# A change to a kernel

A Trainium2 kernel in Tile for eight cores. Each change is traced through the code before it is run; then its result is given, and at the end why.

## The inputs

From the reference program:

~~~python
D_MODEL = 2048
BATCH = 1
SEQ = 256
DEPTH = 1
CHUNK = 64
EPS = 1e-6
SSM_D_INNER = 2048
SSM_HEAD_DIM = 64
SSM_HEADS = SSM_D_INNER // SSM_HEAD_DIM
SSM_GROUPS = 4
SSM_HEADS_PER_GROUP = SSM_HEADS // SSM_GROUPS
SSM_STATE = 128
SSM_CONV = 4
SSD_CHUNK = 64
SSM_CONV_DIM = SSM_D_INNER + 2 * SSM_GROUPS * SSM_STATE
ATTN_HEADS = 16
ATTN_HEAD_DIM = 128
ATTN_D = ATTN_HEADS * ATTN_HEAD_DIM
IDX_HEADS = 16
IDX_HEAD_DIM = 64
TOPK_MAX = 256
ATTN_SCALE = ATTN_HEAD_DIM ** -0.5
IDX_SCALE = (IDX_HEAD_DIM ** -0.5) * (IDX_HEADS ** -0.5)
N_BRANCHES = 2
IN_SPLITS = (
    SSM_D_INNER,
    SSM_CONV_DIM,
    SSM_HEADS,
    ATTN_D,
    ATTN_D,
    ATTN_D,
    ATTN_D,
    IDX_HEADS * IDX_HEAD_DIM,
    IDX_HEAD_DIM,
    IDX_HEADS,
    N_BRANCHES * D_MODEL,
)
D_IN = sum(IN_SPLITS)
BRANCH_IN = SSM_D_INNER + ATTN_D
kernel_name = "hybrid_ssd_dsa_gated_block"
_drawn_inputs = setup_float32
def setup_float32(seed: int = 0) -> dict:
    key = jax.random.key(0)
    ks = jax.random.split(key, 14)
    f32 = jnp.float32
    x = jax.random.normal(ks[0], (BATCH, SEQ, D_MODEL), f32)
    w_in = jax.random.normal(ks[1], (DEPTH, D_MODEL, D_IN), f32) * D_MODEL ** -0.5
    conv_w = jax.random.normal(ks[2], (DEPTH, SSM_CONV, SSM_CONV_DIM), f32) * SSM_CONV ** -0.5
    conv_b = jax.random.normal(ks[3], (DEPTH, SSM_CONV_DIM), f32) * 0.02
    dt0 = jnp.exp(jax.random.uniform(ks[4], (DEPTH, SSM_HEADS), f32, np.log(1e-3), np.log(1e-1)))
    dt_bias = dt0 + jnp.log(-jnp.expm1(-dt0))
    a_log = jnp.log(jax.random.uniform(ks[5], (DEPTH, SSM_HEADS), f32, 1.0, 16.0))
    d_skip = 1.0 + 0.1 * jax.random.normal(ks[6], (DEPTH, SSM_HEADS), f32)
    gn_m = 1.0 + 0.02 * jax.random.normal(ks[7], (DEPTH, SSM_D_INNER), f32)
    gate_bias = 0.02 * jax.random.normal(ks[8], (DEPTH, N_BRANCHES * D_MODEL), f32)
    w_branch = jax.random.normal(ks[9], (DEPTH, BRANCH_IN, D_MODEL), f32) * (BRANCH_IN // N_BRANCHES) ** -0.5
    w_out = jax.random.normal(ks[10], (DEPTH, D_MODEL, D_MODEL), f32) * D_MODEL ** -0.5
    norm_in = 1.0 + 0.02 * jax.random.normal(ks[11], (DEPTH, D_MODEL), f32)
    norm_final = 1.0 + 0.02 * jax.random.normal(ks[12], (D_MODEL,), f32)
    return {"x": x, "w_in": w_in, "conv_w": conv_w, "conv_b": conv_b, "dt_bias": dt_bias,
            "a_log": a_log, "d_skip": d_skip, "gn_m": gn_m, "gate_bias": gate_bias,
            "w_branch": w_branch, "w_out": w_out, "norm_in": norm_in, "norm_final": norm_final}
def setup_float32(seed=0):
    import zlib
    import numpy as np
    out = dict(_drawn_inputs(seed))
    spreads = {}
    factors = {'conv_b': 13.696,
     'gn_m': 85.09,
     'gate_bias': 8.0,
     'norm_in': 3.484,
     'norm_final': 24.634,
     'd_skip': 49.142}
    for name, (base, spread) in spreads.items():
        noise = np.random.default_rng([zlib.crc32(name.encode()), seed]).standard_normal(out[name].shape)
        drawn = base * np.exp(spread * noise) if base else spread * noise
        out[name] = __import__('jax').numpy.asarray(drawn.astype(out[name].dtype))
    for name, factor in factors.items():
        out[name] = (out[name] * factor).astype(out[name].dtype)
    return out
def setup_inputs():
    return {k: jnp.asarray(v).astype(jnp.bfloat16) for k, v in setup_float32(0).items()}
~~~

## The kernel

This version passes the check below.

~~~python
from contextlib import ExitStack
import numpy as np
import ml_dtypes
from concourse import mybir, bass
from concourse.masks import make_identity
BF = mybir.dt.bfloat16
F32 = mybir.dt.float32
ALU = mybir.AluOpType
ACT = mybir.ActivationFunctionType
AX = mybir.AxisListType
GROUPS = [list(range(8))]
NEG = -1e30
ATTN_SCALE = 128 ** -0.5
SHARD = ("core_a", "core_b", "hbm")
C_Z, C_X, C_B, C_C, C_DT = 0, 2048, 4096, 4608, 5120
C_Q, C_K, C_V, C_GA = 5152, 7200, 9248, 11296
C_QI, C_KI, C_GM, C_GB = 13344, 14368, 14448, 16496
def input_shard_spec():
    return {
        "x": (None, None, SHARD),
        "norm_in": (None, SHARD),
        "w_branch": (None, None, SHARD),
        "w_out": (None, None, SHARD),
        "gn_m": (None, SHARD),
        "dt_bias": (None, SHARD),
        "a_log": (None, SHARD),
        "d_skip": (None, SHARD),
        "norm_final": (SHARD,),
    }
def _constants():
    parts = {}
    parts["r512"] = np.full((128, 1), 1 / 512)
    s, t = np.arange(128)[:, None], np.arange(128)[None, :]
    parts["tri"] = np.where(t < s, 0.0, 1.0)
    parts["negm"] = np.where(t < s, NEG, 0.0)
    parts["delta"] = np.zeros((128, 24))
    parts["delta"][np.arange(96), np.arange(96) % 24] = 1
    selh = np.zeros((128, 4, 128))
    for h in range(4):
        for base in (0, 4, 8):
            selh[base + h, h, :] = 1
    parts["selh"] = selh.reshape(128, 512)
    er = np.zeros((128, 4, 4, 24))
    for i in range(4):
        hh, g = divmod(i, 2)
        for r in range(4):
            er[2 * (4 * g + r) + hh, i, r, :] = 1
    parts["er"] = er.reshape(128, 384)
    offs, o = {}, 0
    for k, v in parts.items():
        offs[k] = (o, v.shape[1])
        o += v.shape[1]
    return np.concatenate(list(parts.values()), axis=1).astype(ml_dtypes.bfloat16), offs
def _visible():
    rows = []
    for r in range(8):
        for t in list(range(64 + 8 * r, 72 + 8 * r)) + list(range(128 + 16 * r, 144 + 16 * r)):
            rows.append(np.where(np.arange(256) < (t // 64 + 1) * 64, 0.0, NEG))
    return np.stack(rows).astype(ml_dtypes.bfloat16)
def kernel(tc, ins, outs):
    nc = tc.nc
    x, w_in = ins["x"], ins["w_in"]
    const_np, off = _constants()
    const_d = nc.inline_tensor(const_np, name="consts")
    vis_d = nc.inline_tensor(_visible(), name="vis")
    with ExitStack() as es:
        P = es.enter_context(tc.sbuf_pool(name="sb", bufs=1))
        W = es.enter_context(tc.sbuf_pool(name="wk", bufs=2))
        W8 = es.enter_context(tc.sbuf_pool(name="w8", bufs=9))
        PS = es.enter_context(tc.psum_pool(name="ps", bufs=6))
        PT = es.enter_context(tc.psum_pool(name="pt", bufs=2))
        def ps_tile(shape):
            return PS.tile([128, 512], F32, name="mm")[: shape[0], : shape[1]]
        def tpose(out_dtype):
            t = PT.tile([128, 512], F32, name="tp")[:]
            return t.bitcast(BF) if out_dtype == BF else t
        def w8():
            return W8.tile([128, 16, 256], BF, name="w8")
        qown = P.tile([128, 8, 24], BF, name="qown")
        bcA = P.tile([128, 8, 256], BF, name="bcA")
        bias0 = P.tile([128, 128], BF, name="bias0")
        bias1 = P.tile([128, 256], BF, name="bias1")
        ssall = P.tile([128, 8, 2], F32, name="ssall")
        ymA = [P.tile([128, 8, 256], BF, name=f"ymA{j}") for j in range(2)]
        yaA = P.tile([128, 8, 512], BF, name="yaA")
        mgA = [[P.tile([128, 8, 128], BF, name=f"mgA{t}{c}") for c in range(2)] for t in range(2)]
        finA = [P.tile([128, 8, 256], BF, name=f"finA{t}") for t in range(2)]
        xTs = [P.tile([128, 8, 256], BF, name=f"xT{j}") for j in range(2)]
        ssX = P.tile([128, 9, 2], F32, name="ssX")
        ssE = [P.tile([128, 17], F32, name=f"ssE{t}") for t in range(2)]
        ssA = [s[:, 0:16].rearrange("p (r o) -> p r o", o=2) for s in ssE]
        t1 = P.tile([128, 2, 2, 128], F32, name="t1")
        wrm = t1[:].rearrange("p a b c -> p (a b c)").bitcast(BF)[:, 0:512]
        nc.vector.memset(wrm, 0.0)
        ident = P.tile([128, 128], BF, name="ident")
        make_identity(nc, ident[:])
        ident = ident[:]
        nc.vector.memset(ssX[:, 8, :], 1e-6)
        for s in ssE:
            nc.vector.memset(s[:, 16:17], 1e-6)
        nc.vector.memset(bias0[0:64, 0:64], 0.0)
        nc.vector.memset(bias0[0:64, 64:128], NEG)
        wM = P.tile([128, 16, 112], BF, name="wM")
        shared = [*xTs, ssX, wM, qown, bcA, bias0, bias1, ssall, *ymA, yaA, *mgA[0], *mgA[1], *finA, *ssE]
        cc = es.enter_context(tc.collective(replica_groups=GROUPS, shared_outs=[s[:] for s in shared], sems=21))
        es.enter_context(tc.manual_schedule())
        def gather(k, *pairs, **pat):
            pat = pat or {"repeat": "R p f -> S p R f"}
            inc = sum(cc.remote_dma_broadcast_einops(dst, src, remote_sem=cc.sems[k], **pat) for dst, src in pairs)
            cc.wait_inc(cc.sems[k], inc, acquire=[dst for dst, _ in pairs])
        pw = PT.tile([128, 512], F32, name="tp")
        def warm_up(n):
            for _ in range(n):
                nc.tensor.matmul(pw[:], lhsT=wrm[:, 0:128], rhs=wrm, start=True, stop=True)
        xres = P.tile([128, 2, 256], BF, name="xres")
        gcol = P.tile([128, 2], BF, name="gcol")
        cst = P.tile([128, const_np.shape[1]], BF, name="cst")
        nc.scalar.dma_start(out=xres[:], in_=x[0].rearrange("(t p) d -> p t d", p=128))
        with nc.allow_non_contiguous_dma(reason="per-channel scalars"):
            nc.scalar.dma_start(out=gcol[:], in_=ins["norm_in"][0].rearrange("(k p) -> p k", p=128))
        pid = nc.sync.partition_id()
        warm = P.tile([128, 1], F32, name="warm")
        nc.scalar.activation(warm[:], t1[:, 0, 0, 0:1], ACT.Tanh)
        def C(name, rows=128):
            o, n = off[name]
            return cst[:rows, o:o + n]
        wv = w_in[0].rearrange("(k p) c -> p k c", p=128)
        queue = []
        def stream(out, in_, small=False, after=None):
            d = nc.sync.dma_start(out=out, in_=in_)
            if small:
                return
            if after is None and len(queue) >= 4:
                after = queue[-4]
            if after is not None:
                tc.add_manual_dep(d.ins, after.ins.name,
                                  mybir.DependencyInfo(mybir.DependencyClass.Sync, mybir.DependencyReason.DATA), reason="loads in flight")
            queue.append(d)
        def load_k(t, src, split):
            step = 16 // split
            for s in range(split):
                stream(t[:, s * step:(s + 1) * step, :], src[:, s * step:(s + 1) * step, :])
            return t
        def load_w(o):
            return load_k(w8(), wv[:, :, bass.ds(o, 256)], 4)
        wX = w8()
        by_parity = [slice(8 * i + j, 8 * i + j + 7, 2) for j in range(2) for i in range(2)]
        def load_wX(s, after=None):
            stream(wX[:, by_parity[s], :], wv[:, by_parity[s], bass.ds(pid * 256 + C_X, 256)], after=after)
        load_wX(0)
        load_wX(1)
        warm_up(4)
        gT = P.tile([128, 2], F32, name="gT")
        nc.vector.tensor_copy(gT[:], gcol[:])
        ssx = P.tile([128, 2], F32, name="ssx")
        junk = P.tile([128, 2, 256], BF, name="junk")
        turned = [ps_tile([128, 256]).bitcast(BF)[:, 0:256] for _ in range(2)]
        mine = [P.tile([128, 256], BF, name=f"xTm{j}") for j in range(2)]
        for j in range(2):
            for t in range(2):
                nc.tensor.transpose(turned[j][:, t * 128:(t + 1) * 128], xres[:, t, j * 128:(j + 1) * 128], ident)
        warm_up(5)
        nc.vector.tensor_scalar(mine[0][:], turned[0], gT[:, 0:1], None, ALU.mult)
        turn_odd = nc.scalar.activation(mine[1][:], turned[1], ACT.Copy, scale=gT[:, 1:2])
        for j in range(2):
            gather((18, 19)[j], (xTs[j][:], mine[j][:]))
        nc.scalar.activation(junk[:, 0, :], xres[:, 0, :], ACT.Square, scale=2048 ** -0.5, accum_out=ssx[:, 0:1])
        nc.vector.tensor_tensor_reduce(junk[:, 1, :], xres[:, 1, :], xres[:, 1, :], 1 / 2048, 0.0, ALU.mult, ALU.add, ssx[:, 1:2])
        gather(20, (ssX[:, 0:8, :], ssx[:]))
        load_wX(2, turn_odd)
        load_wX(3)
        wZ = load_w(pid * 256 + C_Z)
        wQ = load_w(pid * 256 + C_Q)
        wMl = P.tile([128, 2, 112], BF, name="wMl")
        stream(wMl[:, :, 0:80], wv[:, bass.ds(pid * 2, 2), C_KI:C_KI + 80], small=True)
        stream(wMl[:, :, 80:112], wv[:, bass.ds(pid * 2, 2), C_DT:C_DT + 32], small=True)
        wQI = load_k(P.tile([128, 16, 128], BF, name="wQI"), wv[:, :, bass.ds(pid * 128 + C_QI, 128)], 4)
        wBC = load_k(P.tile([128, 16, 128], BF, name="wBC"), wv[:, :, bass.ds((pid % 2) * 512 + (pid // 2) * 128 + C_B, 128)], 4)
        q = nc.gpsimd
        rows1 = P.tile([120, 128], BF, name="rows1")
        rows2 = P.tile([128, 128], BF, name="rows2")
        q.memset(rows2[:], 0.0)
        q.dma_start(out=rows1[0:96, :], in_=ins["conv_w"][0].rearrange("k (b p) -> (k b) p", p=128))
        q.dma_start(out=rows1[96:120, :], in_=ins["conv_b"][0].rearrange("(b p) -> b p", p=128))
        q.dma_start(out=rows2[0:32, :], in_=ins["gate_bias"][0].rearrange("(b p) -> b p", p=128))
        q.dma_start(out=rows2[32:34, :], in_=ins["gn_m"][0].rearrange("(k p) -> k p", p=128))
        hv = P.tile([128, 10], BF, name="hv")
        q.dma_start(out=hv[:, 0:4], in_=ins["dt_bias"][0].partition_broadcast(128))
        q.dma_start(out=hv[:, 4:8], in_=ins["a_log"][0].partition_broadcast(128))
        with nc.allow_non_contiguous_dma(reason="per-head scalars"):
            for h in range(2):
                q.dma_start(out=hv[64 * h:64 * h + 64, 8:10], in_=ins["d_skip"][0].rearrange("(j h) -> h j", h=2)[h].partition_broadcast(64))
        pidp = nc.gpsimd.partition_id()
        vis = P.tile([24, 256], BF, name="vis_sb")
        q.dma_start(out=vis[:], in_=vis_d[bass.ds(pidp * 24, 24), :])
        q.memset(cst[:, off["selh"][0]:], 0.0)
        ones = P.tile([128, 128], BF, name="ones")
        q.memset(ones[:], 1.0)
        mhalf = P.tile([128, 2], F32, name="mhalf")
        q.memset(mhalf[:], -0.5)
        u = P.tile([128, 3, 260], F32, name="u")
        q.memset(u[:, :, 0:4], 0.0)
        a3 = P.tile([128, 2, 128], BF, name="a3")
        wown = P.tile([128, 24], BF, name="wown")
        kT = P.tile([128, 2, 256], BF, name="kTi")
        selw = P.tile([128, 4, 128], BF, name="selw")
        rel = P.tile([128, 4, 256], BF, name="rel")
        for pad in (a3, wown, kT, selw, rel):
            q.memset(pad[:], 0.0)
        def rsqrt(out, total):
            nc.gpsimd.tensor_tensor(out, total, mhalf[:, :total.shape[1]], ALU.pow)
        low = off["selh"][0]
        stream(cst[:, 0:low], const_d[:, 0:low], small=True)
        stream(cst[0:16, low:], const_d[0:16, low:], small=True)
        wK = load_w(pid * 256 + C_K)
        wVv = load_w(pid * 256 + C_V)
        wGA = load_w(pid * 256 + C_GA)
        wG = [load_w(pid * 256 + C_GM)]
        rss = P.tile([128, 2], F32, name="rss")
        def xT(k, t0=0, t1=256):
            return xTs[k % 2][:, k // 2, t0:t1]
        def split2(cols, n):
            parts = P.tile([128, 2, 2], BF, name=f"{n}_s")
            nc.vector.tensor_copy(parts[:, 0, :], cols)
            nc.vector.tensor_tensor(parts[:, 1, :], cols, parts[:, 0, :], ALU.subtract)
            return parts
        def spread(parts):
            ps = ps_tile([128, 256])
            for t in range(2):
                for i in range(2):
                    nc.tensor.matmul(ps[:, t * 128:(t + 1) * 128], lhsT=parts[:, i, t:t + 1].to_broadcast([128, 128]), rhs=ident,
                                     start=i == 0, stop=i == 1)
            return ps
        def proj(w, c0, m, tok0=0, mid=None):
            ps = ps_tile([m, 256 - tok0])
            mid = {8: mid} if callable(mid) else mid or {}
            for k in range(16):
                if k in mid:
                    mid[k]()
                nc.tensor.matmul(ps, lhsT=w[:, k, c0:c0 + m], rhs=xT(k, tok0), start=k == 0, stop=k == 15)
            return ps
        def proj2(w, mids=(), order=range(16)):
            ps = [ps_tile([128, 256]) for _ in range(2)]
            for kq in range(4):
                if kq in mids:
                    mids[kq]()
                for c in range(2):
                    for i in range(4 * kq, 4 * kq + 4):
                        k = order[i]
                        nc.tensor.matmul(ps[c], lhsT=w[:, k, c * 128:(c + 1) * 128], rhs=xT(k), start=i == 0, stop=i == 15)
            return ps
        def normed_half(ps):
            half = W.tile([128, 256], F32, name="half")
            nc.vector.scalar_tensor_tensor(half[:], ps, 0.5, rb[:], ALU.mult, ALU.mult)
            return half
        def tanh(a):
            th = W.tile([128, 256], F32, name="th")
            nc.scalar.activation(th[:], a, ACT.Tanh)
            return th
        def silu_of(o, th, half):
            nc.vector.scalar_tensor_tensor(o[:], th[:], 1.0, half, ALU.add, ALU.mult)
        psX = proj2(wX, order=[*range(0, 16, 2), *range(1, 16, 2)])
        nc.vector.tensor_reduce(rss[:], ssX[:].rearrange("p r o -> p o r"), AX.X, ALU.add)
        rsqrt(rss[:], rss[:])
        wG.append(load_w(pid * 256 + C_GB))
        wbv = ins["w_branch"][0].rearrange("(k p) c -> p k c", p=128)
        wbr = [load_k(w8(), wbv[:, b * 16:(b + 1) * 16, :], 4) for b in range(2)]
        rsd = rss
        cw = P.tile([128, 4, 3], F32, name="cw")
        cbias = P.tile([128, 3], F32, name="cbias")
        rb = P.tile([128, 256], F32, name="rb")
        gbias = P.tile([128, 2, 2], F32, name="gbias")
        gn = P.tile([128, 2], F32, name="gn")
        hvf = P.tile([128, 10], F32, name="hvf")
        pidv = nc.vector.partition_id()
        def params():
            ps1 = tpose(BF)
            nc.tensor.transpose(ps1[:, 0:120], rows1[:], ident[0:120, 0:120])
            cwv = ps1[:, 0:96].rearrange("p (k b) -> p k b", b=24)
            nc.vector.tensor_scalar(cw[:, :, 0:2], cwv[:, :, bass.ds(pidv * 2, 2)], 0.5, None, ALU.mult)
            bcb = (pidv % 2) * 4 + pidv // 2 + 16
            nc.vector.tensor_scalar(cw[:, :, 2:3], cwv[:, :, bass.ds(bcb, 1)], 0.5, None, ALU.mult)
            nc.vector.tensor_scalar(cbias[:, 0:2], ps1[:, bass.ds(pidv * 2 + 96, 2)], 0.5, None, ALU.mult)
            nc.vector.tensor_scalar(cbias[:, 2:3], ps1[:, bass.ds(bcb + 96, 1)], 0.5, None, ALU.mult)
        rparts = split2(rss[:], "rsd")
        def rows():
            ps = spread(rparts)
            nc.vector.tensor_copy(rb[:], ps)
            ps2 = tpose(BF)
            nc.tensor.transpose(ps2[:, 0:128], rows2[:], ident)
            nc.vector.tensor_scalar(gbias[:], ps2[:, 0:32].rearrange("p (b c) -> p b c", c=16)[:, :, bass.ds(pidv * 2, 2)], 0.5, None, ALU.mult)
            nc.vector.tensor_copy(gn[:], ps2[:, 32:34])
            nc.vector.tensor_copy(hvf[:], hv[:])
        dtb, dcol = hvf[:, 0:4], hvf[:, 8:10]
        acc = [P.tile([128, 256], F32, name=f"acc{i}") for i in range(3)]
        cv = [P.tile([128, 256], BF, name=f"cv{i}") for i in range(3)]
        def conv_in(i, ps):
            nc.vector.tensor_tensor(u[:, i, 4:260], ps, rb[:], ALU.mult)
            nc.scalar.activation(acc[i][:], u[:, i, 4:260], ACT.Identity, scale=cw[:, 3, i:i + 1], bias=cbias[:, i:i + 1])
        def tap(i, k):
            nc.vector.scalar_tensor_tensor(acc[i][:], u[:, i, 1 + k:257 + k], cw[:, k, i:i + 1], acc[i][:], ALU.mult, ALU.add)
        psZ = proj2(wZ, mids={1: params, 2: rows})
        aneg = P.tile([128, 4], F32, name="aneg")
        nc.scalar.activation(aneg[:], hvf[:, 4:8], ACT.Exp)
        gather(14, (wM[:].rearrange("p (r k) c -> p r (k c)", k=2), wMl[:].rearrange("p k c -> p (k c)")))
        conv_in(0, psX[0])
        conv_in(1, psX[1])
        for k in range(3):
            for i in range(2):
                tap(i, k)
        thx = [tanh(acc[i][:]) for i in range(2)]
        for i in range(2):
            silu_of(cv[i], thx[i], acc[i][:])
        hz, thz = [], []
        for j in range(2):
            hz.append(normed_half(psZ[j]))
            thz.append(tanh(hz[j][:]))
        pida = nc.scalar.partition_id()
        def qk_drain(ps, sc, name):
            o = P.tile([128, 256], BF, name=name)
            nc.vector.scalar_tensor_tensor(o[:], ps, sc, rb[:], ALU.mult, ALU.mult)
            return o
        psQ = proj2(wQ)
        zs = [P.tile([128, 256], F32, name=f"zs{j}") for j in range(2)]
        for j in range(2):
            silu_of(zs[j], thz[j], hz[j][:])
        qT = [qk_drain(psQ[j], ATTN_SCALE, f"qT{j}") for j in range(2)]
        nc.vector.tensor_copy(wM[:, :, 80:84], wM[:, :, bass.ds(pidv * 4 + 80, 4)])
        psq = proj(wQI, 0, 128, 64)
        qall = P.tile([128, 8, 24], BF, name="qall")
        nc.scalar.copy(qall[:, :, 0:8], psq[:, 0:64].rearrange("p (s f) -> p s f", f=8))
        nc.scalar.copy(qall[:, :, 8:24], psq[:, 64:192].rearrange("p (s f) -> p s f", f=16))
        gather(0, (qown[:], qall[:]), rearrange="R p S f -> S p R f")
        psM = ps_tile([128, 256])
        kw = P.tile([128, 2, 80], BF, name="kw")
        dtx = P.tile([128, 2, 4], F32, name="dtx")
        for t in range(2):
            pm = psM[:, t * 128:t * 128 + 84]
            for k in range(16):
                nc.tensor.matmul(pm, lhsT=xT(k, t * 128, (t + 1) * 128), rhs=wM[:, k, 0:84], start=k == 0, stop=k == 15)
        for t in range(2):
            nc.vector.tensor_scalar(kw[:, t, :], psM[:, t * 128:t * 128 + 80], rsd[:, t:t + 1], None, ALU.mult)
        for t in range(2):
            nc.vector.scalar_tensor_tensor(dtx[:, t, :], psM[:, t * 128 + 80:t * 128 + 84], rsd[:, t:t + 1], dtb, ALU.mult, ALU.add)
        dte = P.tile([128, 2, 4], F32, name="dte")
        nc.scalar.activation(dte[:], dtx[:], ACT.Abs)
        nc.scalar.activation(dte[:], dte[:], ACT.Exp, scale=-1.0)
        def keys():
            pkw = tpose(BF)
            for t in range(2):
                nc.tensor.transpose(pkw[0:80, t * 128:(t + 1) * 128], kw[:, t, :], ident)
            nc.vector.tensor_copy(kT[0:64, 0, :], pkw[0:64, 0:256])
            nc.scalar.copy(kT[64:128, 1, :], pkw[0:64, 0:256])
            nc.scalar.copy(wown[0:16, 0:8], pkw[64:80, bass.ds(pida * 8 + 64, 8)])
            nc.scalar.copy(wown[0:16, 8:24], pkw[64:80, bass.ds(pida * 16 + 128, 16)])
        psB = proj(wBC, 0, 128, mid=keys)
        psw = tpose(F32)
        prel = []
        def scores():
            for i in range(4):
                nc.tensor.matmul(psw[0:96, i * 24:(i + 1) * 24], lhsT=C("er")[:, i * 96:(i + 1) * 96], rhs=wown[:], start=True, stop=True)
            for hh in range(2):
                ps = ps_tile([96, 512])
                for g in range(2):
                    nc.tensor.matmul(ps[:, g * 256:(g + 1) * 256], lhsT=qown[:, 4 * g:4 * g + 4, :].rearrange("p r t -> p (r t)"),
                                     rhs=kT[:, hh, :], start=True, stop=True)
                prel.append(ps.rearrange("p (g s) -> p g s", g=2))
        psK = [proj(wK, 0, 128, mid={6: scores})]
        conv_in(2, psB)
        nc.vector.tensor_tensor(selw[0:96, :, 0:24], psw[0:96, 0:96].rearrange("p (i t) -> p i t", t=24),
                                C("delta", 96).unsqueeze(1).to_broadcast([96, 4, 24]), ALU.mult)
        for k in range(3):
            tap(2, k)
        for hh in range(2):
            nc.scalar.activation(rel[0:96, 2 * hh:2 * hh + 2, :], prel[hh], ACT.Relu)
        thb = tanh(acc[2][:])
        psc = ps_tile([128, 256])
        for i in range(4):
            nc.tensor.matmul(psc, lhsT=selw[:, i, :], rhs=rel[:, i, :], start=i == 0, stop=i == 3)
        silu_of(cv[2], thb, acc[2][:])
        gather(1, (bcA[:], cv[2][:]))
        nc.scalar.activation(dte[:], dte[:], ACT.Ln, bias=1.0)
        nc.scalar.activation(warm[:], warm[:], ACT.Exp)
        work = [W.tile([24, 256], F32, name="work")]
        nc.vector.tensor_tensor(work[0][:], psc[0:24, :], vis[:], ALU.add)
        def top8(between=None):
            m8 = W.tile([24, 8], F32, name="m8")
            nc.vector.max(m8[:], work[0][:])
            if between:
                between()
            nxt = W.tile([24, 256], F32, name="work")
            nc.vector.match_replace(nxt[:], m8[:], work[0][:], -3e38)
            work[0] = nxt
        dt = P.tile([128, 2, 4], F32, name="dt")
        dta = P.tile([128, 2, 4], F32, name="dta")
        d3 = P.tile([128, 2, 3, 4], BF, name="d3")
        pac = tpose(F32)
        def acum():
            part = [d3[:, t].rearrange("p a h -> p (a h)") for t in range(2)]
            nc.tensor.matmul(pac[:, 0:12], lhsT=C("tri"), rhs=part[0], start=True, stop=True)
            nc.tensor.matmul(pac[:, 12:24], lhsT=C("tri"), rhs=part[1], start=True, stop=False)
            nc.tensor.matmul(pac[:, 12:24], lhsT=ones[:], rhs=part[0], start=False, stop=True)
        kkT = [qk_drain(psK[0], 1.0, "kT0")]
        nc.vector.scalar_tensor_tensor(dt[:], dtx[:], 0.0, dte[:], ALU.max, ALU.add)
        top8(lambda: nc.vector.scalar_tensor_tensor(dta[:], dt[:], -1.0, aneg[:].unsqueeze(1).to_broadcast([128, 2, 4]), ALU.mult, ALU.mult))
        nc.vector.tensor_copy(d3[:, :, 0, :], dta[:])
        top8(lambda: nc.vector.tensor_tensor(dta[:], dta[:], d3[:, :, 0, :], ALU.subtract))
        nc.vector.tensor_copy(d3[:, :, 1, :], dta[:])
        top8(lambda: nc.vector.tensor_tensor(d3[:, :, 2, :], dta[:], d3[:, :, 1, :], ALU.subtract))
        psK.append(proj(wK, 128, 128))
        vv = P.tile([128, 2, 256], BF, name="vv")
        def v_proj(t, at, mid):
            ps = ps_tile([128, 256])
            for k in range(16):
                if k == at:
                    mid()
                nc.tensor.matmul(ps, lhsT=xT(k, t * 128, (t + 1) * 128), rhs=wVv[:, k, :], start=k == 0, stop=k == 15)
            return ps
        psV = [v_proj(0, 13, acum)]
        av = a3[:, :, 0:12].rearrange("p t (a h) -> p t a h", h=4)
        ac = P.tile([128, 2, 4], F32, name="ac")
        nac = P.tile([128, 2, 4], F32, name="nac")
        nc.vector.tensor_reduce(ac[:], pac[:, 0:24].rearrange("p (t a h) -> p t h a", t=2, a=3), AX.X, ALU.add)
        kkT.append(qk_drain(psK[1], 1.0, "kT1"))
        nc.vector.tensor_copy(av[:, :, 0, :], ac[:])
        nc.vector.tensor_scalar(nac[:], ac[:], -1.0, None, ALU.mult)
        def second_part():
            nc.vector.tensor_copy(av[:, :, 1, :], ac[:])
            nc.vector.tensor_tensor(av[:, :, 2, :], ac[:], av[:, :, 1, :], ALU.subtract)
        nc.vector.tensor_tensor(ac[:], ac[:], av[:, :, 0, :], ALU.subtract)
        top8(second_part)
        top8()
        asp = P.tile([128, 256], BF, name="asp")
        xdt = P.tile([128, 2, 4, 64], BF, name="xdt")
        def turn():
            pas = tpose(BF)
            for t in range(2):
                nc.tensor.transpose(pas[:, t * 128:(t + 1) * 128], a3[:, t], ident)
            nc.vector.tensor_copy(asp[:], pas[:, 0:256])
            pst = tpose(BF)
            for t in range(2):
                for j in range(2):
                    nc.tensor.transpose(pst[:, t * 256 + j * 128:t * 256 + (j + 1) * 128], cv[j][:, t * 128:(t + 1) * 128], ident)
            top8()
            nc.vector.tensor_tensor(xdt[:], pst[:, 0:512].rearrange("p (t h e) -> p t h e", t=2, e=64),
                                    dt[:].unsqueeze(3).to_broadcast([128, 2, 4, 64]), ALU.mult)
        nc.scalar.activation(vv[:, 0, :], psV[0], ACT.Identity, scale=rsd[:, 0:1])
        psV.append(v_proj(1, 12, turn))
        top8()
        BC = P.tile([128, 2, 256], BF, name="BC")
        nc.scalar.copy(BC[:], bcA[:, bass.ds((pida // 2) * 2, 2), :])
        nc.scalar.activation(vv[:, 1, :], psV[1], ACT.Identity, scale=rsd[:, 1:2])
        pcb = ps_tile([128, 384])
        nc.tensor.matmul(pcb[:, 0:256], lhsT=BC[:, 0, 0:128], rhs=BC[:, 1, :], start=True, stop=True)
        nc.tensor.matmul(pcb[:, 256:384], lhsT=BC[:, 0, 128:256], rhs=BC[:, 1, 128:256], start=True, stop=True)
        cbs = P.tile([128, 384], F32, name="cbs")
        nc.scalar.copy(cbs[:], pcb)
        def decay(h):
            pd = ps_tile([128, 384])
            sel = C("selh")[:, h * 128:(h + 1) * 128]
            nc.tensor.matmul(pd[:, 0:256], lhsT=sel, rhs=asp[:], start=True, stop=False)
            nc.tensor.matmul(pd[:, 0:128], lhsT=ident, rhs=C("negm"), start=False, stop=True)
            nc.tensor.matmul(pd[:, 256:384], lhsT=sel, rhs=asp[:, 128:256], start=True, stop=False)
            nc.tensor.matmul(pd[:, 256:384], lhsT=ident, rhs=C("negm"), start=False, stop=True)
            dec = P.tile([128, 384], F32, name=f"dec{h}")
            nc.scalar.activation(dec[:, 0:256], pd[:, 0:256], ACT.Exp, bias=nac[:, 0, h:h + 1])
            nc.scalar.activation(dec[:, 256:384], pd[:, 256:384], ACT.Exp, bias=nac[:, 1, h:h + 1])
            return dec
        MT = []
        def weigh(dec, eng):
            m = P.tile([128, 384], BF, name=f"MT{len(MT)}")
            eng.tensor_tensor(m[:], dec[:], cbs[:], ALU.mult)
            MT.append(m)
        dec4 = [decay(h) for h in range(4)]
        for h in range(4):
            weigh(dec4[h], nc.vector if h % 2 else nc.gpsimd)
        top8()
        mb = P.tile([24, 256], BF, name="mb")
        nc.vector.tensor_scalar(mb[:], work[0][:], -2e38, NEG, ALU.is_gt, ALU.mult)
        gather(2, (bias0[64:128, :], mb[0:8, 0:128]), (bias1[:], mb[8:24, :]), repeat="R p f -> S (R p) f")
        yz, sq = [], []
        def ssd_out(j):
            py = ps_tile([128, 256])
            for hh in range(2):
                h = 2 * j + hh
                o = py[hh * 64:(hh + 1) * 64, :]
                nc.tensor.matmul(o, lhsT=xdt[:, 0, h, :], rhs=MT[h][:, 0:256], start=True, stop=False)
                nc.tensor.matmul(o[:, 128:256], lhsT=xdt[:, 1, h, :], rhs=MT[h][:, 256:384], start=False, stop=True)
            y = P.tile([128, 256], F32, name=f"yz{j}")
            nc.vector.scalar_tensor_tensor(y[:], cv[j][:], dcol[:, j:j + 1], py, ALU.mult, ALU.add)
            nc.vector.tensor_tensor(y[:], y[:], zs[j][:], ALU.mult)
            yz.append(y)
            s = P.tile([128, 256], BF, name=f"sq{j}")
            nc.scalar.activation(s[:], y[:], ACT.Square)
            sq.append(s)
        sg = [P.tile([128, 256], F32, name=f"sg{h}") for h in range(2)]
        psGA = proj(wGA, 0, 128)
        hg = normed_half(psGA)
        thg = tanh(hg[:])
        psGA = proj(wGA, 128, 128, mid={4: lambda: (ssd_out(0), ssd_out(1))})
        silu_of(sg[0], thg, hg[:])
        hg = normed_half(psGA)
        thg = tanh(hg[:])
        ya = P.tile([128, 512], BF, name="ya")
        ya_last = [None]
        def logits(h):
            pl, p, sm = [], [], []
            for t in range(2):
                n = 128 * (t + 1)
                pl.append(ps_tile([128, n]))
                nc.tensor.matmul(pl[t], lhsT=qT[h][:, t * 128:(t + 1) * 128], rhs=kkT[h][:, 0:n], start=True, stop=True)
            for t in range(2):
                n = 128 * (t + 1)
                nl = W.tile([128, 256], F32, name=f"nl{t}")
                nm = W.tile([128, 1], F32, name=f"nm{t}")
                nc.vector.tensor_tensor_reduce(nl[:, 0:n], pl[t], (bias0 if t == 0 else bias1)[:], -1.0, 3e38, ALU.add, ALU.min, nm[:])
                p.append(nl)
                sm.append(W.tile([128, 1], F32, name=f"sm{t}"))
                nc.scalar.activation(p[t][:, 0:n], nl[:, 0:n], ACT.Exp, bias=nm[:], scale=-1.0, accum_out=sm[t][:])
            return p, sm
        def softmax(p, sm):
            pn = []
            for t in range(2):
                n = 128 * (t + 1)
                rs = W.tile([128, 1], F32, name=f"rs{t}")
                nc.vector.reciprocal(rs[:], sm[t][:])
                pn.append(W.tile([128, 256], BF, name=f"pn{t}"))
                nc.vector.tensor_scalar(pn[t][:, 0:n], p[t][:, 0:n], rs[:], None, ALU.mult)
            return pn
        def transposed(pn):
            ptp = tpose(BF)
            for t in range(2):
                for s in range(t + 1):
                    c0 = 256 if s else t * 128
                    nc.tensor.transpose(ptp[:, c0:c0 + 128], pn[t][:, s * 128:(s + 1) * 128], ident)
            pT = W.tile([128, 384], BF, name="pT")
            nc.vector.tensor_copy(pT[:], ptp[:, 0:384])
            return pT
        def values(h, pT):
            po = ps_tile([128, 256])
            nc.tensor.matmul(po, lhsT=vv[:, 0, h * 128:(h + 1) * 128], rhs=pT[:, 0:256], start=True, stop=False)
            nc.tensor.matmul(po[:, 128:256], lhsT=vv[:, 1, h * 128:(h + 1) * 128], rhs=pT[:, 256:384], start=False, stop=True)
            ya_last[0] = nc.vector.tensor_tensor(ya[:, h * 256:(h + 1) * 256], po, sg[h][:], ALU.mult)
        tg = [P.tile([128, 2, 2, 128], F32, name=f"tg{b}") for b in range(2)]
        def gate_drain(b, c, ps):
            half = normed_half(ps)
            nc.scalar.activation(tg[b][:, :, c, :], half[:].rearrange("p (t n) -> p t n", t=2), ACT.Tanh, bias=gbias[:, b, c:c + 1])
        ssc = P.tile([128, 2], F32, name="ssc")
        def sums():
            pss = tpose(F32)
            for t in range(2):
                for j in range(2):
                    nc.tensor.matmul(pss[:, t:t + 1], lhsT=sq[j][:, t * 128:(t + 1) * 128], rhs=C("r512"), start=j == 0, stop=j == 1)
            nc.vector.tensor_copy(ssc[:], pss[:, 0:2])
            gather(3, (ssall[:], ssc[:]))
        psG = proj(wG[0], 0, 128, mid={10: sums})
        silu_of(sg[1], thg, hg[:])
        l0 = logits(0)
        l1 = logits(1)
        gss = P.tile([128, 2], F32, name="gss")
        g0 = (pidv // 2) * 2
        nc.vector.scalar_tensor_tensor(gss[:], ssall[:, bass.ds(g0, 1), :].rearrange("p o f -> p (o f)"), 1e-6,
                                       ssall[:, bass.ds(g0 + 1, 1), :].rearrange("p o f -> p (o f)"), ALU.add, ALU.add)
        rsqrt(gss[:], gss[:])
        gate_drain(0, 0, psG)
        pn0 = softmax(*l0)
        gparts = split2(gss[:], "grs")
        psG = proj(wG[0], 128, 128)
        pT, pn1 = [], []
        ym = P.tile([128, 512], BF, name="ym")
        def norm_m():
            pg = spread(gparts)
            for j in range(2):
                nc.vector.scalar_tensor_tensor(ym[:, j * 256:(j + 1) * 256], yz[j][:], gn[:, j:j + 1], pg, ALU.mult, ALU.mult)
                gather((4, 17)[j], (ymA[j][:], ym[:, j * 256:(j + 1) * 256]))
        psG01 = psG
        psG = proj(wG[1], 0, 128, mid={2: lambda: pT.append(transposed(pn0)), 4: norm_m,
                                            12: lambda: (pn1.extend(softmax(*l1)), values(0, pT[0]))})
        gate_drain(0, 1, psG01)
        pT1 = transposed(pn1)
        gate_drain(1, 0, psG)
        psG = proj(wG[1], 128, 128, mid=lambda: values(1, pT1))
        gather(5, (yaA[:], ya[:]))
        gate_drain(1, 1, psG)
        first = len(queue)
        wo = load_k(w8(), ins["w_out"][0].rearrange("(k p) c -> p k c", p=128), 4)
        nf_bc = P.tile([128, 256], BF, name="nf_bc")
        stream(nf_bc[:], ins["norm_final"][:].partition_broadcast(128))
        tc.add_manual_dep(queue[first].ins, ya_last[0].ins.name,
                          mybir.DependencyInfo(mybir.DependencyClass.Sync, mybir.DependencyReason.DATA), reason="gathers first")
        pm = [ps_tile([128, 256]) for _ in range(2)]
        for j in range(2):
            for c in range(2):
                for r in range(8):
                    nc.tensor.matmul(pm[c], lhsT=wbr[0][:, 2 * r + j, c * 128:(c + 1) * 128], rhs=ymA[j][:, r, :],
                                     start=j == 0 and r == 0, stop=j == 1 and r == 7)
        for c in range(2):
            nc.vector.scalar_tensor_tensor(t1[:, :, c, :], tg[0][:, :, c, :], 1.0, pm[c].rearrange("p (t n) -> p t n", t=2), ALU.add, ALU.mult)
        for t in range(2):
            for c in range(2):
                pc = ps_tile([128, 128])
                for k in range(16):
                    o = (k % 2) * 256 + t * 128
                    nc.tensor.matmul(pc, lhsT=wbr[1][:, k, c * 128:(c + 1) * 128], rhs=yaA[:, k // 2, o:o + 128], start=k == 0, stop=k == 15)
                t2 = W.tile([128, 128], F32, name="t2")
                nc.vector.scalar_tensor_tensor(t2[:], tg[1][:, t, c], 1.0, pc, ALU.add, ALU.mult)
                mg = P.tile([128, 128], BF, name=f"mg{t}{c}")
                nc.vector.tensor_tensor(mg[:], t1[:, t, c], t2[:], ALU.add)
                gather(6 + 2 * t + c, (mgA[t][c][:], mg[:]))
        def final_scale(t):
            tot = W.tile([128, 1], F32, name="tot")
            nc.vector.tensor_reduce(tot[:], ssE[t][:], AX.X, ALU.add)
            rf = W.tile([128, 1], F32, name="rf")
            rsqrt(rf[:], tot[:])
            return rf
        for t in range(2):
            po = [ps_tile([128, 128]) for _ in range(2)]
            def first(h):
                for r in range(8):
                    nc.tensor.matmul(po[h], lhsT=mgA[t][0][:, r, :], rhs=wo[:, 2 * r, h * 128:(h + 1) * 128], start=r == 0, stop=False)
            first(0)
            v = W.tile([128, 256], F32, name="half")
            sq2 = W.tile([128, 256], F32, name="th")
            ssf = P.tile([128, 2], F32, name=f"ssf{t}")
            for h in range(2):
                hs = slice(h * 128, (h + 1) * 128)
                if h == 1:
                    first(1)
                for r in range(8):
                    nc.tensor.matmul(po[h], lhsT=mgA[t][1][:, r, :], rhs=wo[:, 2 * r + 1, hs], start=False, stop=r == 7)
                nc.vector.scalar_tensor_tensor(v[:, hs], po[h], 0.5, xres[:, t, hs], ALU.mult, ALU.add)
                nc.scalar.activation(sq2[:, hs], v[:, hs], ACT.Square, scale=2048 ** -0.5, accum_out=ssf[:, h:h + 1])
                fin = P.tile([128, 128], BF, name=f"fin{t}{h}")
                nc.vector.tensor_tensor(fin[:], v[:, hs], nf_bc[:, hs], ALU.mult)
                if h == 0:
                    gather(10 + 2 * t, (finA[t][:, :, hs], fin[:]))
                    if t == 1:
                        rf = [final_scale(0)]
                else:
                    gather(15 + t, (ssA[t], ssf[:]))
                    gather(11 + 2 * t, (finA[t][:, :, hs], fin[:]))
        ob = [w8()[:, 0:8, :] for _ in range(2)]
        def scaled(t, i, eng):
            rs = slice(2 * i, 2 * i + 2)
            if eng is nc.scalar:
                eng.activation(ob[t][:, rs, :], finA[t][:, rs, :], ACT.Copy, scale=rf[t][:])
            else:
                eng.tensor_scalar(ob[t][:, rs, :], finA[t][:, rs, :], rf[t][:], None, ALU.mult)
        def store(t, i, n=1, eng=nc.sync):
            eng.dma_start(out=outs[0][0, t * 128:(t + 1) * 128, i * 512:(i + n) * 512],
                          in_=ob[t][:, 2 * i:2 * (i + n), :].rearrange("p r c -> p (r c)"))
        for i in range(2):
            scaled(0, i, nc.vector)
            store(0, i)
        rf.append(final_scale(1))
        for i in range(2, 4):
            scaled(0, i, nc.scalar)
        store(0, 2, 2, nc.scalar)
        for i in range(4):
            scaled(1, i, nc.vector)
            store(1, i, 1, nc.scalar if i % 2 else nc.sync)
~~~

## The check

Each version is built for the chip and then run in the instruction-level simulator with its race detector on. The run must end, and the outputs must be finite and agree with the reference within bounds. A version can fail by a data race, a semaphore race, a deadlock, NaN or inf, wrong values, a read of memory that it has not written, or a refusal by the build. The simulator fills memory that was never written with NaN and refuses most reads of bytes that still belong to an earlier tile. Tile gives a tile its slot at its first write; tiles of one tag take their slots in the order in which the code first writes them, while other ready work may be reordered; a deadlock over slots is found when the kernel is built. The race detector takes semaphore waits and drains, with what follows from them, as order. Queue order serves between TensorE's matmuls and transposes, except in the row-tile case below; on another engine it does not order a compute instruction's write after an earlier compute instruction's read, whatever the distance. It also counts as data races, when nothing orders them, two engines on one PSUM bank and 32-partition quadrant, reads included; two matmuls from different row tiles of one tiling mode into one bank and quadrant; and two Pool instructions in which different Q7 cores both read or both write the same 16 partitions, the cores being counted from each operand's start partition. A wait on an engine's compute instruction covers its earlier compute instructions. Most reads of SBUF or PSUM bytes last written under another tensor's name are refused, padding included.

## Change 1, to the kernel above

~~~diff
--- before.py
+++ after.py
@@ -143,12 +143,20 @@
             return t
         def load_w(o):
             return load_k(w8(), wv[:, :, bass.ds(o, 256)], 4)
-        wX = w8()
+        wX, wZ = w8(), w8()
         by_parity = [slice(8 * i + j, 8 * i + j + 7, 2) for j in range(2) for i in range(2)]
-        def load_wX(s, after=None):
-            stream(wX[:, by_parity[s], :], wv[:, by_parity[s], bass.ds(pid * 256 + C_X, 256)], after=after)
-        load_wX(0)
-        load_wX(1)
+        def load_part(w, o, s, after=None):
+            stream(w[:, by_parity[s], :], wv[:, by_parity[s], bass.ds(pid * 256 + o, 256)], after=after)
+        load_part(wX, C_X, 0)
+        load_part(wX, C_X, 1)
+        q = nc.gpsimd
+        rows1 = P.tile([120, 128], BF, name="rows1")
+        rows2 = P.tile([128, 128], BF, name="rows2")
+        q.memset(rows2[:], 0.0)
+        q.dma_start(out=rows1[0:96, :], in_=ins["conv_w"][0].rearrange("k (b p) -> (k b) p", p=128))
+        q.dma_start(out=rows1[96:120, :], in_=ins["conv_b"][0].rearrange("(b p) -> b p", p=128))
+        q.dma_start(out=rows2[0:32, :], in_=ins["gate_bias"][0].rearrange("(b p) -> b p", p=128))
+        q.dma_start(out=rows2[32:34, :], in_=ins["gn_m"][0].rearrange("(k p) -> k p", p=128))
         warm_up(4)
         gT = P.tile([128, 2], F32, name="gT")
         nc.vector.tensor_copy(gT[:], gcol[:])
@@ -160,30 +168,27 @@
             for t in range(2):
                 nc.tensor.transpose(turned[j][:, t * 128:(t + 1) * 128], xres[:, t, j * 128:(j + 1) * 128], ident)
         warm_up(5)
-        nc.vector.tensor_scalar(mine[0][:], turned[0], gT[:, 0:1], None, ALU.mult)
-        turn_odd = nc.scalar.activation(mine[1][:], turned[1], ACT.Copy, scale=gT[:, 1:2])
-        for j in range(2):
-            gather((18, 19)[j], (xTs[j][:], mine[j][:]))
+        even = nc.vector.tensor_scalar(mine[0][:], turned[0], gT[:, 0:1], None, ALU.mult)
+        gather(18, (xTs[0][:], mine[0][:]))
         nc.scalar.activation(junk[:, 0, :], xres[:, 0, :], ACT.Square, scale=2048 ** -0.5, accum_out=ssx[:, 0:1])
         nc.vector.tensor_tensor_reduce(junk[:, 1, :], xres[:, 1, :], xres[:, 1, :], 1 / 2048, 0.0, ALU.mult, ALU.add, ssx[:, 1:2])
         gather(20, (ssX[:, 0:8, :], ssx[:]))
-        load_wX(2, turn_odd)
-        load_wX(3)
-        wZ = load_w(pid * 256 + C_Z)
+        odd = nc.scalar.activation(mine[1][:], turned[1], ACT.Copy, scale=gT[:, 1:2])
+        tc.add_manual_dep(odd.ins, queue[1].ins.name,
+                          mybir.DependencyInfo(mybir.DependencyClass.Sync, mybir.DependencyReason.DATA), reason="the odd blocks queue last")
+        gather(19, (xTs[1][:], mine[1][:]))
+        load_part(wZ, C_Z, 0, even)
+        load_part(wZ, C_Z, 1)
+        load_part(wX, C_X, 2)
+        load_part(wX, C_X, 3, odd)
+        load_part(wZ, C_Z, 2)
+        load_part(wZ, C_Z, 3)
         wQ = load_w(pid * 256 + C_Q)
         wMl = P.tile([128, 2, 112], BF, name="wMl")
         stream(wMl[:, :, 0:80], wv[:, bass.ds(pid * 2, 2), C_KI:C_KI + 80], small=True)
         stream(wMl[:, :, 80:112], wv[:, bass.ds(pid * 2, 2), C_DT:C_DT + 32], small=True)
         wQI = load_k(P.tile([128, 16, 128], BF, name="wQI"), wv[:, :, bass.ds(pid * 128 + C_QI, 128)], 4)
         wBC = load_k(P.tile([128, 16, 128], BF, name="wBC"), wv[:, :, bass.ds((pid % 2) * 512 + (pid // 2) * 128 + C_B, 128)], 4)
-        q = nc.gpsimd
-        rows1 = P.tile([120, 128], BF, name="rows1")
-        rows2 = P.tile([128, 128], BF, name="rows2")
-        q.memset(rows2[:], 0.0)
-        q.dma_start(out=rows1[0:96, :], in_=ins["conv_w"][0].rearrange("k (b p) -> (k b) p", p=128))
-        q.dma_start(out=rows1[96:120, :], in_=ins["conv_b"][0].rearrange("(b p) -> b p", p=128))
-        q.dma_start(out=rows2[0:32, :], in_=ins["gate_bias"][0].rearrange("(b p) -> b p", p=128))
-        q.dma_start(out=rows2[32:34, :], in_=ins["gn_m"][0].rearrange("(k p) -> k p", p=128))
         hv = P.tile([128, 10], BF, name="hv")
         q.dma_start(out=hv[:, 0:4], in_=ins["dt_bias"][0].partition_broadcast(128))
         q.dma_start(out=hv[:, 4:8], in_=ins["a_log"][0].partition_broadcast(128))
@@ -193,7 +198,6 @@
         pidp = nc.gpsimd.partition_id()
         vis = P.tile([24, 256], BF, name="vis_sb")
         q.dma_start(out=vis[:], in_=vis_d[bass.ds(pidp * 24, 24), :])
-        q.memset(cst[:, off["selh"][0]:], 0.0)
         ones = P.tile([128, 128], BF, name="ones")
         q.memset(ones[:], 1.0)
         mhalf = P.tile([128, 2], F32, name="mhalf")
@@ -205,8 +209,6 @@
         kT = P.tile([128, 2, 256], BF, name="kTi")
         selw = P.tile([128, 4, 128], BF, name="selw")
         rel = P.tile([128, 4, 256], BF, name="rel")
-        for pad in (a3, wown, kT, selw, rel):
-            q.memset(pad[:], 0.0)
         def rsqrt(out, total):
             nc.gpsimd.tensor_tensor(out, total, mhalf[:, :total.shape[1]], ALU.pow)
         low = off["selh"][0]
@@ -239,15 +241,19 @@
                     mid[k]()
                 nc.tensor.matmul(ps, lhsT=w[:, k, c0:c0 + m], rhs=xT(k, tok0), start=k == 0, stop=k == 15)
             return ps
-        def proj2(w, mids=(), order=range(16)):
+        def half2(ps, w, parity):
+            for i in range(2):
+                for c in range(2):
+                    for k in range(8 * i + parity, 8 * i + parity + 7, 2):
+                        nc.tensor.matmul(ps[c], lhsT=w[:, k, c * 128:(c + 1) * 128], rhs=xT(k), start=k == 0, stop=k == 15)
+        def proj2(w, mids=()):
             ps = [ps_tile([128, 256]) for _ in range(2)]
             for kq in range(4):
                 if kq in mids:
                     mids[kq]()
                 for c in range(2):
-                    for i in range(4 * kq, 4 * kq + 4):
-                        k = order[i]
-                        nc.tensor.matmul(ps[c], lhsT=w[:, k, c * 128:(c + 1) * 128], rhs=xT(k), start=i == 0, stop=i == 15)
+                    for k in range(4 * kq, 4 * kq + 4):
+                        nc.tensor.matmul(ps[c], lhsT=w[:, k, c * 128:(c + 1) * 128], rhs=xT(k), start=k == 0, stop=k == 15)
             return ps
         def normed_half(ps):
             half = W.tile([128, 256], F32, name="half")
@@ -259,9 +265,16 @@
             return th
         def silu_of(o, th, half):
             nc.vector.scalar_tensor_tensor(o[:], th[:], 1.0, half, ALU.add, ALU.mult)
-        psX = proj2(wX, order=[*range(0, 16, 2), *range(1, 16, 2)])
+        psX = [ps_tile([128, 256]) for _ in range(2)]
+        psZ = [ps_tile([128, 256]) for _ in range(2)]
+        half2(psX, wX, 0)
+        half2(psZ, wZ, 0)
+        half2(psX, wX, 1)
         nc.vector.tensor_reduce(rss[:], ssX[:].rearrange("p r o -> p o r"), AX.X, ALU.add)
         rsqrt(rss[:], rss[:])
+        q.memset(cst[:, off["selh"][0]:], 0.0)
+        for pad in (a3, wown, kT, selw, rel):
+            q.memset(pad[:], 0.0)
         wG.append(load_w(pid * 256 + C_GB))
         wbv = ins["w_branch"][0].rearrange("(k p) c -> p k c", p=128)
         wbr = [load_k(w8(), wbv[:, b * 16:(b + 1) * 16, :], 4) for b in range(2)]
@@ -299,7 +312,9 @@
             nc.scalar.activation(acc[i][:], u[:, i, 4:260], ACT.Identity, scale=cw[:, 3, i:i + 1], bias=cbias[:, i:i + 1])
         def tap(i, k):
             nc.vector.scalar_tensor_tensor(acc[i][:], u[:, i, 1 + k:257 + k], cw[:, k, i:i + 1], acc[i][:], ALU.mult, ALU.add)
-        psZ = proj2(wZ, mids={1: params, 2: rows})
+        params()
+        rows()
+        half2(psZ, wZ, 1)
         aneg = P.tile([128, 4], F32, name="aneg")
         nc.scalar.activation(aneg[:], hvf[:, 4:8], ACT.Exp)
         gather(14, (wM[:].rearrange("p (r k) c -> p r (k c)", k=2), wMl[:].rearrange("p k c -> p (k c)")))
~~~

### Trace

1. The diff in order.
 - `wX, wZ = w8(), w8()`: both handles of tag `w8` (9 slots) are made early, and `load_wX` becomes `load_part(w, o, s, after)`.
 - The Pool block that fills `rows1` and `rows2` moves before `warm_up(4)`.
 - `mine[1]` and gather 19 move behind the squares and gather 20; `odd` gets a manual dependency on `queue[1]`.
 - Quarters of wZ interleave with quarters of wX.
 - `q.memset(cst[:, off["selh"][0]:], 0.0)` and the memsets of a3, wown, kT, selw, rel move behind `rsqrt(rss[:], rss[:])`.
 - `half2` is added and `proj2` loses `order`. psX and psZ run as even and odd halves, with `params()` and `rows()` called between them.

2. Load queue. Does a wait point forward? Stream order is X0, X1, Z0(even), Z1, X2, X3(odd), Z2, Z3. At Z1 the queue has length 3, so no wait is added. At X2 it has length 4, so `queue[-4]` is X0. At Z2 it has length 6, so `queue[-4]` is Z0. `odd` waits on X1, issued earlier on SP, and X3 waits on `odd`. `even` needs only `turned[0]` and gT. Every edge points to an earlier instruction, so there is no cycle here.

3. Load coverage. `by_parity` gives blocks 0,2,4,6; 8,10,12,14; 1,3,5,7; 9,11,13,15. Both wX and wZ receive s = 0..3, so all 16 blocks are written. First writes of tag w8 go X, Z, Q, K, V, GA, GM, GB, br0: nine, as before. br1 takes wX's slot. Its load is traced after `half2(psX, wX, 1)`, the last reader of wX, so the slot frees without needing anything later.

4. Gathers. Semaphores 18, 20 and 19 each belong to one gather. Their order changes to 18, 20, 19 on every core alike. Each destination is acquired in its own call, before its matmuls. Nothing is shared between them.

5. PSUM. The `mm` tag has 6 slots: turned 2, psX 2, psZ 2. `spread` inside `rows()` is the seventh tile and takes the slot of `turned[0]`, whose reader `even` is long issued. psZ stays open across `rows()` in its own two banks. Could a start clear another group? The Trainium skill's PSUM page puts the zero region at one 2 KiB bank by the written quadrants, and each tile has its own bank. In `half2(ps, w, 0)`, k runs 0,2,4,6 for c=0, then for c=1, then 8..14; start comes only at k=0. Parity 1 runs 1..7 and 9..15, with stop at 15. The sums are complete. `tpose` uses the two `tp` slots: `pw` has had its last use, and params and rows take one each.

6. `rows()` reads rparts, made by `split2(rss[:], "rsd")` before the call. `params()` reads rows1 and writes cw and cbias before `conv_in`. hvf is written in `rows()` before the Exp into aneg. All are in order.

7. Moved pad memsets. Who writes these tiles first? kT and wown are written in `keys()`, selw and rel around the scores, a3 through `av`. All of these come after the new position, so the zeros stay beneath the data. This suspicion closes.

8. The memset of cst. Does anything write these columns before its new place? `stream(cst[0:16, low:], const_d[0:16, low:], small=True)` does, with `low = off["selh"][0]`. That line stays where it was, ahead of `wK = load_w(...)`, and so ahead of psX and the new `q.memset(cst[:, off["selh"][0]:], 0.0)`. Previously the memset zeroed rows 0..127 and then the load filled rows 0..15. Now the load comes first and the memset covers the same bytes on all 128 partitions.

9. Is this a race? Both name tile `cst` and overlap in rows 0:16. The framework tracks write-after-write in traced order, so the memset waits for the load. The result is ordered: columns from `low` on (selh 512, er 384) are all zero. In `_constants`, selh has ones only in rows 0..11 and er only in rows 0..15, so every useful one is erased. Nothing reloads them.

10. First consumer, er. In `scores()`, `psw` = er.T @ wown = 0, so selw = 0 and psc = 0. `work` becomes just vis (0 or -1e30). `top8` then chooses among ties: finite, but the selection is wrong. This is already a wrong-value fault.

11. Second consumer, selh. In `decay(h)`, `sel` is zero, so pd is 0 plus negm on the diagonal blocks. The activation computes exp(pd + nac[s]). Correctly, pd holds ac[t], and ac[t] - ac[s] is at most 0 where t is not before s. Now the unmasked exponent is nac[s] = -ac[s], positive and growing with s.

12. How large? The normalised input carries norm_in times 3.484, so the dt projection has spread about 3.5 around a bias between about -6.9 and -2.2. Softplus then averages roughly 0.15 to 0.5. Over 256 tokens the sum is tens to over a hundred, multiplied by A of 1 to 16: hundreds for many heads. fp32 exp overflows above about 88.7. The Trainium skill's page on activation LUTs lists +Inf as a special result of x', not a clamp to a finite maximum, and its tables have saturation cubics; overflow to inf is the natural result.

13. Follow inf. `dec` holds inf in rows with large s. `weigh` multiplies it by cbs, giving inf in MT. In `ssd_out` the matmul sums inf against xdt of both signs, and inf minus inf is NaN. y, sq and ssc follow, and gather 3 spreads ssc within the groups. ym then carries NaN to all cores through gathers 4 and 17, and every output mixes it in through wbr.

14. Weighing. Loads, slots, banks and gathers hold. The moved memset erases selh and er on every schedule. Both wrong index scores and overflowing decay follow, and non-finite values are expected to be what the check meets.

Verdict before the run: it produces NaN or inf (chance of passing: 2 in 100).

### Result

The version produced NaN or inf.

~~~text
concourse.bass_interp.WorkerFailure: Worker process crashed during simulation: 1 (exit code 1), 2 (exit code 1), 3 (exit code 1), 5 (exit code 1), 6 (exit code 1), 7 (exit code 1), 8 (exit code 1)
Worker 1 raised bass_rust.NonfiniteError: dt.float32@mm_727_set:[[512, 128], [1, 256]]_acted has 6109 nonfinite elements, 18.6431884765625%
(The other workers' errors are in this exception's `raised`, and on stderr.)
~~~

## Trying a fix

Steps 8, 9 and 11 to 13 found this. Worker 1's 6109 nonfinite elements in `mm_727_set`, 128 by 256, are likely `py` of `ssd_out`, fed by the overflowed decay. The cst memset must again precede the streams that fill rows 0 to 15.

~~~diff
--- before.py
+++ after.py
@@ -199,4 +199,5 @@
         vis = P.tile([24, 256], BF, name="vis_sb")
         q.dma_start(out=vis[:], in_=vis_d[bass.ds(pidp * 24, 24), :])
+        q.memset(cst[:, off["selh"][0]:], 0.0)
         ones = P.tile([128, 128], BF, name="ones")
         q.memset(ones[:], 1.0)
@@ -273,5 +274,4 @@
         nc.vector.tensor_reduce(rss[:], ssX[:].rearrange("p r o -> p o r"), AX.X, ALU.add)
         rsqrt(rss[:], rss[:])
-        q.memset(cst[:, off["selh"][0]:], 0.0)
         for pad in (a3, wown, kT, selw, rel):
             q.memset(pad[:], 0.0)
~~~

The zeros now come first and the load of `cst[0:16, low:]` waits for them, so selh and er keep their ones. The other moved memsets still precede every write to their tiles. The load waits on one Pool memset, as in the passing kernel, and that memset needs no later load. No tile or slot is added. What remains is a fault in the interleaved halves or the later gather 19 that the early stop hid. Chance of passing: 91 in 100.

The patched version passed the check.

The pass confirms the cause, and the patch cures the fault with no order on `cst` beyond the first kernel's; the patched version was not run on a chip. It gives up only the later place of the cst memset. "likely `py` of `ssd_out`" is false: the Exp over `pd[:, 0:256]` has 256 - s unmasked columns in row s, and rows 87 to 127 are 41 rows with 149 such columns on average: 41 * 149 = 6109. The run stopped at this Exp, so step 13's path beyond the inf in `dec` was not reached.

## Why change 1 failed

Of two ordered writes to the same bytes, the later one stays. The rule comes from the code: Tile keeps the traced order of a memset and a load that write the same bytes of one tile. Before the change the zeros were traced first, so the load of rows 0 to 15 stood. A chip would be harmed too, since the order of the two writes is the program's own: selectors and index scores would be zero there (not run).

The trace in hindsight. The forecast was right, by the true cause. Steps 8 and 9 decided it, and steps 10 and 11 follow the zeros to their consumers.

Step 12 is false in "averages roughly 0.15 to 0.5": with spread 3.5, biases -6.9 and -2.2 give about 0.06 and 0.7. The overflow survives this. Step 12 also passes over the same page's remark that out-of-range inputs are clamped to ±max, so the page alone did not make inf the natural result. The run settles that doubt for the simulator.

Step 13 is false in "gather 3 spreads ssc within the groups": the broadcast reaches all eight cores, and only the read at `g0` and `g0 + 1` is by pairs.

To carry over. When a memset that lays zeros under a partial load is moved, check that it still comes before the load of the same columns, and follow each table in those columns to its first consumer.
